# A change to a kernel

A Trainium2 kernel in Tile. Each change is traced through the code before it is run; then its result is given, and at the end why.

## The inputs

From the reference program:

~~~python
D_MODEL = 1024
BATCH = 1
SEQ = 512
DEPTH = 1
GLA_HEADS = 4
GLA_DK = 128
GLA_DV = 128
GLA_RANK = 16
GLA_TAU = 16.0
GLA_CHUNK = 64
CONV_CH = D_MODEL // 2
CONV_K = 3
SWA_Q_HEADS = 8
SWA_KV_HEADS = 2
SWA_HEAD_DIM = 64
SWA_WINDOW = 128
D_FF = 2816
FFN_CONV_K = 3
N_BRANCH = 3
EPS = 1e-6
MIX_SIZES = (
    GLA_HEADS * GLA_DK,
    GLA_HEADS * GLA_DK,
    GLA_HEADS * GLA_DV,
    GLA_HEADS * GLA_DV,
    GLA_RANK,
    CONV_CH,
    CONV_CH,
    CONV_CH,
    SWA_Q_HEADS * SWA_HEAD_DIM,
    SWA_KV_HEADS * SWA_HEAD_DIM,
    SWA_KV_HEADS * SWA_HEAD_DIM,
    N_BRANCH * D_MODEL,
)
D_IN_TOTAL = sum(MIX_SIZES)
DEPTH_2 = 2
ATTN_HEADS = 8
ATTN_HEAD_DIM = 64
ATTN_WIDTH = ATTN_HEADS * ATTN_HEAD_DIM
IDX_HEADS = 4
IDX_HEAD_DIM = 64
MAX_TOPK = 256
Q_BLOCK = 128
HGRN_HEADS = 4
HGRN_KEY_DIM = 128
HGRN_VAL_DIM = 128
HGRN_F_WIDTH = HGRN_HEADS * HGRN_KEY_DIM
HGRN_WIDTH = HGRN_HEADS * HGRN_VAL_DIM
HGRN_CHUNK = 64
D_FF_2 = -(-8 * D_MODEL // (3 * 256)) * 256
def setup_inputs(seed=0):
    out = dict(first_inputs(seed))
    for name, value in second_inputs(seed + 1).items():
        if name != "x":
            out[name + "_2"] = value
    return out
def setup_inputs(seed=0):
    import zlib
    import numpy as np
    out = dict(_drawn_inputs(seed))
    spreads = {}
    factors = {'gla_b_alpha': 8.0,
     'gla_norm_g': 7.172,
     'swa_sinks': 8.0,
     'g_ffn': 3.686,
     'norm_mix_2': 5.458,
     'norm_ffn_2': 4.767,
     'q_norm_2': 8.0,
     'k_norm_2': 8.0,
     'hgrn_norm_2': 8.0,
     'hgrn_lower_bound_2': 6.152}
    for name, (base, spread) in spreads.items():
        noise = np.random.default_rng([zlib.crc32(name.encode()), seed]).standard_normal(out[name].shape)
        drawn = base * np.exp(spread * noise) if base else spread * noise
        out[name] = __import__('jax').numpy.asarray(drawn.astype(out[name].dtype))
    for name, factor in factors.items():
        out[name] = (out[name] * factor).astype(out[name].dtype)
    return out
~~~

## The kernel

This version passes the check below. Parts that the changes do not touch are left out, as marked.

~~~python
import math
from contextlib import ExitStack
import numpy as np
import concourse.bass as bass
import concourse.tile as tile
from concourse import mybir
from concourse._compat import with_exitstack
F32 = mybir.dt.float32
F32R = mybir.dt.float32r
I32 = mybir.dt.int32
U8 = mybir.dt.uint8
AF = mybir.ActivationFunctionType
OP = mybir.AluOpType
AX = mybir.AxisListType
P = 128
T = 512
NT = 4
KD = 8
KF = 22
EPS = 1e-6
NEG = -1e30
UNSEEN = -2e38
TAKEN = -3e38
VEC = {}
# ... lines 25 to 30 left out
NVEC = _n
CST = {}
# ... lines 33 to 36 left out
NCST = _n
LEVELS = (32, 16, 8, 4, 2, 1)
def constants():
    c = np.zeros((P, NCST), np.float32)
    def put(name, a):
        c[:, CST[name][0]:CST[name][1]] = a
    i = np.arange(P)[:, None]
    j = np.arange(P)[None, :]
    put("ident", i == j)
    put("inv", np.float32(10000.0) ** (-np.arange(0, 64, 2, dtype=np.float32) / np.float32(64)))
    k = np.arange(2 * P)[None, :]
    dist = P + i - k
# ... lines 49 to 52 left out
    for h in LEVELS:
        n = np.repeat(np.arange(64 // h), h)[None, :]
        m.append((i // (2 * h) == n) & (i % (2 * h) < h))
    return c, np.concatenate(m, axis=1).astype(np.float32)
class Builder:
    def __init__(self, ctx, tc, A):
        self.tc = tc
        self.nc = tc.nc
        self.A = A
        pool = lambda name, **kw: ctx.enter_context(tc.tile_pool(name=name, **kw))
        self.cp = pool("consts", bufs=1)
        self.hp = pool("resid", bufs=1)
        self.wp = pool("weights", bufs=3)
        self.xp = pool("acts", bufs=1)
        self.bp = pool("work", bufs=1)
        self.sp = pool("small", bufs=1)
        self.pp = pool("psum", bufs=4, space=bass.MemoryType.PSUM)
        self.count = 0
        self.mixing()
        self.dbg = {}
    def t(self, name, dtype=F32, shape=None):
        return self.bp.tile(shape or [P, T], dtype, name=name, tag="t", bufs=self.NB)
    NB = 45
    NU = 8
    def mixing(self):
        self.lows = [self.nc.gpsimd, self.nc.gpsimd, self.nc.vector]
    def feeding(self):
        self.lows = [self.nc.vector]
    def u(self, name, dtype=F32, shape=None):
        return self.bp.tile(shape or [P, T], dtype, name=name, tag="u", bufs=self.NU)
    def small(self, name, n, bufs=3, dtype=F32):
        return self.sp.tile([P, n], dtype, name=name, tag=f"s{n}_{name}", bufs=bufs)
    def mm(self, shape=None):
        return self.pp.tile(shape or [P, T], F32, name="mm", tag="mm", bufs=3)
    def at(self, shape=None):
        return self.pp.tile(shape or [P, T], F32, name="at", tag="at", bufs=5)
    def vec(self, name, i=0):
        a = VEC[name][0] + i
        return self.vecs[:, a:a + 1]
    def cst(self, name):
        a, b = CST[name]
        return self.csts[:, a:b]
    def mul(self, out, a, b, pool=False):
        (self.nc.gpsimd if pool else self.nc.vector).tensor_tensor(out, a, b, op=OP.mult)
    def weights(self, src, n):
        nc = self.nc
        with self.tc.high_priority():
            raw = self.wp.tile([P, n, P], F32, name="wraw", tag="wraw", bufs=3)
            nc.sync.dma_start(raw, src)
            wh = self.wp.tile([P, n, P], F32R, name="whi", tag="whi", bufs=3)
            wl = self.wp.tile([P, n, P], F32R, name="wlo", tag="wlo", bufs=3)
            nc.scalar.copy(wh, raw)
            eng = self.lows[self.count % len(self.lows)]
            self.count += 1
            eng.tensor_tensor(wl, raw, wh.bitcast(F32), op=OP.subtract)
        return wh, wl
    def accumulate(self, ps, w, xs, first=True, last=True):
        wh, wl = w
        n = len(xs)
        for i, (xh, xl) in enumerate(xs):
            self.nc.tensor.matmul(ps, wl[:, i, :], xh, start=first and i == 0, stop=False)
            self.nc.tensor.matmul(ps, wh[:, i, :], xl, start=False, stop=False)
            self.nc.tensor.matmul(ps, wh[:, i, :], xh, start=False, stop=last and i == n - 1)
    def project(self, src, X):
        w = self.first if self.first is not None else self.weights(src, len(X))
        self.first = None
        ps = self.mm()
        self.accumulate(ps, w, X)
        return ps
    def evict(self, out, ps, other=None, scale=None):
        with self.tc.high_priority():
            other = self.rstd if other is None else other
            if scale is None:
                self.nc.vector.tensor_tensor(out, ps, other, op=OP.mult)
            else:
                self.nc.vector.scalar_tensor_tensor(out, ps, scale, other, op0=OP.mult, op1=OP.mult)
        return out
    def project_long(self, src, X):
        ps = self.mm()
        n = len(X)
        for k in range(0, n, 8):
            e = min(k + 8, n)
            self.accumulate(ps, self.weights(src[:, k:e, :], e - k), X[k:e], first=k == 0, last=e == n)
        return ps
    def split(self, x, name, pool=False):
        hi = self.t(name + "h", F32R)
        lo = self.t(name + "l", F32R)
        self.nc.scalar.copy(hi, x)
        (self.nc.gpsimd if pool else self.nc.vector).tensor_sub(lo, x, hi.bitcast(F32))
        return hi, lo
    def scaled(self, ps, name, pool=None):
        o = self.t(name)
        self.evict(o, ps)
        return o
    def rsqrt(self, v, n):
        nc = self.nc
        y = self.small("rsq_y", n)
        w = self.small("rsq_w", n)
        nc.vector.tensor_scalar(y.bitcast(I32), v.bitcast(I32), -0.5, 1597463007.0, op0=OP.mult, op1=OP.add)
        for _ in range(3):
            nc.vector.tensor_tensor(w, v, y, op=OP.mult)
            nc.vector.scalar_tensor_tensor(w, w, -0.5, y, op0=OP.mult, op1=OP.mult)
            nc.vector.scalar_tensor_tensor(y, w, 1.5, y, op0=OP.add, op1=OP.mult)
        return y
    def transpose4(self, src, dst, idx=None):
        ps = self.at([P, NT, P])
        for t in range(NT):
            self.nc.tensor.transpose(ps[:, t, :], src[:, t * P:(t + 1) * P], self.ident)
        if dst is not None:
            self.nc.scalar.copy(dst, ps)
        return ps
    def sum_squares(self, pieces):
        ps = self.at([P, NT, 2])
        n = len(pieces)
        for t in range(NT):
            for i, a in enumerate(pieces):
                self.nc.tensor.matmul(ps[:, t, :], a[:, t * P:(t + 1) * P], self.ones[:, 0:2],
                                      start=i == 0, stop=i == n - 1)
        return ps[:, :, 0]
    def broadcast(self, col, name):
        nc = self.nc
        dg = self.u("diag", shape=[P, NT, P])
        for t in range(NT):
            nc.vector.tensor_scalar(dg[:, t, :], self.ident, col[:, t:t + 1], None, op0=OP.mult)
        ps = self.at()
        nc.tensor.matmul(ps, self.ones, dg.rearrange("p t q -> p (t q)"), start=True, stop=True)
        o = self.u(name) if name == "rstd1" else self.xp.tile([P, T], F32, name=name, tag="rstd", bufs=1)
        nc.scalar.copy(o, ps)
        return o
    def squares(self, h, acc, d, name):
        nc = self.nc
        if d == 0:
            nc.scalar.activation(acc, h, AF.Square)
            return None
        sq = self.u("sq")
        nc.scalar.activation(sq, h, AF.Square)
        if d < KD - 1:
            nc.gpsimd.tensor_tensor(acc, acc, sq, op=OP.add)
            return None
        return sq
    def make_x(self, d, h, g):
        nc = self.nc
        hi = self.xp.tile([P, T], F32R, name="xh", tag="xh", bufs=KD)
        lo = self.xp.tile([P, T], F32R, name="xl", tag="xl", bufs=KD)
        nc.scalar.activation(hi, h, AF.Copy, scale=g)
        nc.vector.scalar_tensor_tensor(lo, h, g, hi.bitcast(F32), op0=OP.mult, op1=OP.subtract)
        return hi, lo
    def normed(self, gname, update):
        nc = self.nc
        acc = self.u("acc")
        X = []
# ... lines 204 to 212 left out
    def normed_twice(self, g1, g2, update):
        nc = self.nc
        acc = self.u("acc")
        acc2 = self.u("acc2")
        X = []
# ... lines 218 to 241 left out
    def setup(self):
        nc, A, cp = self.nc, self.A, self.cp
        self.vecs = cp.tile([P, NVEC], F32, name="vecs")
        self.csts = cp.tile([P, NCST], F32, name="csts")
        self.ident = self.cst("ident")
        self.ones = cp.tile([P, P], F32, name="ones")
        self.h = [self.hp.tile([P, T], F32, name=f"h{d}") for d in range(KD)]
# ... lines 249 to 256 left out
    def late_setup(self):
        nc, A, cp = self.nc, self.A, self.cp
        self.masks = cp.tile([P, NT * 640], U8, name="masks")
        for a, n in ((0, P), (P, P)) + tuple((2 * P + 64 * i, 64) for i in range(6)):
            if a in (0, 2 * P):
                m = self.u("mask")
                b, w = a, min(2 * P if a == 0 else 6 * 64, T)
                nc.sync.dma_start(m[:, 0:w], A["masks"][:, a:a + w])
            nc.vector.tensor_copy(self.masks[:, NT * a:NT * (a + n)].rearrange("p (t c) -> p t c", t=NT),
                                  m[:, None, a - b:a - b + n].to_broadcast([P, NT, n]))
        self.pos = cp.tile([P, NT], I32, name="pos")
        nc.sync.dma_start(self.pos, A["pos"])
        self.sink = cp.tile([P, 8], F32, name="sink")
        nc.sync.dma_start(self.sink, A["rows"][:, 512:520])
    def log_sigmoid(self, x, name):
        nc = self.nc
        a = self.u(name + "a")
        nc.scalar.activation(a, x, AF.Abs)
        nc.scalar.activation(a, a, AF.Sigmoid)
        nc.scalar.activation(a, a, AF.Ln)
        o = self.t(name)
        nc.vector.scalar_tensor_tensor(o, x, 0.0, a, op0=OP.min, op1=OP.add)
        return o
    def chunk(self, ap, n=NT):
        return ap.rearrange("p (n c) -> p n c", n=n)
    def level(self, B, q, k, h, escale):
# ... lines 283 to 285 left out
        D = self.u("lvd")
# ... lines 287 to 291 left out
        X = self.u("lvx")
# ... lines 293 to 298 left out
    def level64(self, B, q, k, escale, AT):
        nc = self.nc
        X = self.level(B, q, k, 64, escale)
        ps = self.at([P, NT, 64])
        for t in range(NT):
            nc.tensor.matmul(ps[0:64, t, :], X[:, t * P:t * P + 64], X[:, t * P + 64:(t + 1) * P],
                             start=True, stop=True)
        nc.vector.tensor_copy(self.chunk(AT)[0:64, :, 64:P], ps[0:64])
    def recurrence(self, B, q, k, v, AT, escale, gcols, gate, name):
        nc = self.nc
        E = self.u("rE")
# ... lines 310 to 314 left out
        D = self.u("rD")
# ... lines 316 to 325 left out
        S = self.u("rS", shape=[P, NT - 1, P])
# ... lines 327 to 338 left out
        nc.vector.reduce_sum(ss, sq, axis=AX.X)
        nc.vector.tensor_scalar(ss, ss, 1.0 / P, EPS, op0=OP.mult, op1=OP.add)
        r = self.rsqrt(ss, NT)
        on = self.u("ron", shape=[P, NT, P])
# ... lines 343 to 347 left out
    def gla_head(self, B, q, k, v, gate, name):
        nc = self.nc
        AT = self.t("AT")
        nc.gpsimd.memset(AT, 0.0)
        n = 8
        D = self.u("gD")
        nc.vector.tensor_tensor(self.chunk(D, n), self.chunk(B, n),
                                self.chunk(B, n)[:, :, 31:32].to_broadcast([P, n, 64]), op=OP.subtract)
        E = self.u("gE")
# ... lines 357 to 366 left out
    def hgrn_head(self, B, q, k, v, gate, name):
        nc = self.nc
        AT = self.t("AT")
        nc.gpsimd.memset(AT, 0.0)
        ps = self.at([P, NT, P])
        for t in range(NT):
            nc.tensor.matmul(ps[:, t, :], k[:, t * P:(t + 1) * P], q[:, t * P:(t + 1) * P], start=True, stop=True)
        nc.vector.copy_predicated(AT, self.masks[:, T:2 * T], ps.rearrange("p n c -> p (n c)"))
        self.level64(B, q, k, 1.0, AT)
        for i, h in enumerate(LEVELS):
            X = self.level(B, q, k, h, 1.0)
            ps = self.at([P, NT, 64])
            m = 64 // h
            for t in range(NT):
                rhs = X[:, t * P:(t + 1) * P].rearrange("p (n s r) -> p n s r", n=m, s=2)[:, :, 1, :]
                nc.tensor.matmul(ps[:, t, :].rearrange("p (n r) -> p n r", n=m), X[:, t * P:(t + 1) * P], rhs,
                                 start=True, stop=True)
            n = T // (2 * h)
            out = AT.rearrange("p (n s r) -> p n s r", n=n, s=2)[:, :, 1, :]
            mk = self.masks[:, 2 * T + i * 256:2 * T + (i + 1) * 256].rearrange("p (n r) -> p n r", n=n)
            nc.vector.copy_predicated(out, mk, ps.rearrange("p t (n r) -> p (t n) r", n=m))
        return self.recurrence(B, q, k, v, AT, 1.0, None, gate, name)
    def scan(self, x, name):
        o = self.t(name)
        for t in range(NT):
            c = slice(t * P, (t + 1) * P)
            self.nc.vector.tensor_tensor_scan(o[:, c], self.ones, x[:, c], 0.0, op0=OP.mult, op1=OP.add)
        return o
    def tokens(self, ps, name):
        nc = self.nc
        d = self.u(name + "d")
        self.evict(d, ps)
        o = self.t(name, shape=[P, NT, P])
        self.transpose4(d, o)
        return o
    def probs_to_out(self, heads, den, vs, name):
        nc = self.nc
    def first_mix(self, X):
        nc, A = self.nc, self.A
        W = A["w_in"]
        it = iter(range(W.shape[0]))
        proj = lambda: self.project(W[next(it)], X)
        self.late_setup()
        sq = [self.evict(self.t("sq"), proj(), scale=0.125) for _ in range(4)]
        sk = self.scaled(proj(), "sk")
        sv = self.tokens(proj(), "sv")
        bias = [self.t("alibi", shape=[P, 2, 2 * P]) for _ in range(4)]
        for m in range(4):
            for s in range(2):
                nc.gpsimd.tensor_scalar(bias[m][:, s, :], self.cst("dist"), 2.0 ** -(2 * m + s + 1), None, op0=OP.mult)
        nsink = self.cp.tile([P, 8], F32, name="nsink")
        sink = self.sink
        nc.vector.tensor_scalar(nsink, sink, -1.0, None, op0=OP.mult)
        oT = [[self.t("so") for _ in range(4)] for _ in range(1)][0]
        for n in range(NT):
            w = P if n == 0 else 2 * P
            nm = self.small("nm", 8)
            Ls = {}
            for m2 in (0, 2):
                ps = [self.at([P, 2, 2 * P]) for _ in range(2)]
                L = [self.u("sL", shape=[P, 2, 2 * P]) for _ in range(2)]
                for m in range(2):
                    for s in range(2):
                        r = slice(64 * s, 64 * s + 64)
                        nc.tensor.matmul(ps[s][:, m, 0:w], sq[m2 + m][r, n * P:(n + 1) * P],
                                         sk[r, (n + 1) * P - w:(n + 1) * P], start=True, stop=True)
                for m in range(2):
                    for s in range(2):
                        hd = m2 + m + 4 * s
                        Ls[hd] = L[s][:, m, 0:w]
                        nc.vector.tensor_tensor_reduce(Ls[hd], ps[s][:, m, 0:w], bias[hd // 2][:, hd % 2, 2 * P - w:],
                                                       -1.0, 3e38, op0=OP.add, op1=OP.min, accum_out=nm[:, hd:hd + 1])
            nc.vector.tensor_tensor(nm, nm, nsink, op=OP.min)
            den = self.small("den", 8)
            es = self.small("es", 8)
            nc.vector.tensor_tensor(es, nm, sink, op=OP.add)
            nc.scalar.activation(es, es, AF.Exp)
            o = self.at([P, 8, 64])
            for h2 in range(0, 8, 2):
                pt = self.at([P, 2, 2, P])
                for s in range(2):
                    hd = h2 + s
                    nc.scalar.activation(Ls[hd], Ls[hd], AF.Exp, scale=-1.0,
                                         bias=nm[:, hd:hd + 1], accum_out=den[:, hd:hd + 1])
                    for kb in range(w // P):
                        nc.tensor.transpose(pt[:, s, kb, :], Ls[hd][:, kb * P:(kb + 1) * P], self.ident)
                PT = self.u("sPT", shape=[P, 2, 2, P])
                nc.scalar.copy(PT[:, :, 0:w // P, :], pt[:, :, 0:w // P, :])
                for s in range(2):
                    hd = h2 + s
                    for kb in range(w // P):
                        nc.tensor.matmul(o[:, hd, :], PT[:, s, kb, :],
# ... lines 459 to 461 left out
            nc.vector.reciprocal(den, den)
            on = self.u("son", shape=[P, 8, 64])
            nc.vector.tensor_tensor(on, o, den[:, :, None].to_broadcast([P, 8, 64]), op=OP.mult)
            ps = self.transpose4(on.rearrange("p n c -> p (n c)"), None)
            for m in range(4):
                nc.scalar.copy(oT[m][:, n * P:(n + 1) * P], ps[:, m, :])
        yswa = [self.split(oT[m], "ys") for m in range(4)]
        self.dump("yswa", [a for a, b in yswa])
        walpha = self.t("walpha")[0:16, :]
        nc.sync.dma_start(walpha, A["walpha"])
        ga = self.evict(self.t("ga"), proj())
        B, ygla = [], []
        for hd in range(4):
            ps = self.at()
            nc.tensor.matmul(ps, walpha[:, hd * P:(hd + 1) * P], ga[0:16, :], start=True, stop=True)
            x = self.u("alpha")
            nc.vector.tensor_scalar(x, ps, self.vec("b_alpha", hd), None, op0=OP.add)
            B.append(self.scan(self.log_sigmoid(x, "loga"), f"B{hd}"))
        for hd in range(4):
            k = self.scaled(proj(), "gk")
            q = self.evict(self.t("gq"), proj(), scale=128 ** -0.5)
            v = self.tokens(proj(), "gv")
            g = self.scaled(proj(), "gr")
            nc.scalar.activation(g, g, AF.Silu)
            nc.gpsimd.tensor_scalar(g, g, self.vec("gla_g", hd), None, op0=OP.mult)
            ygla.append(self.gla_head(B[hd], q, k, v, g, "yg"))
        self.dump("ygla", [a for a, b in ygla])
        yconv = []
        for c in range(4):
            cx = self.u("cx")
            self.evict(cx, proj())
            cc = self.u("cc")
            self.evict(cc, proj())
            nc.gpsimd.tensor_tensor(cc, cc, cx, op=OP.mult)
            y = self.conv(cc, [self.vec("conv_w", 4 * i + c) for i in range(3)], self.u("cy"))
            cb = self.u("cb")
            self.evict(cb, proj())
            nc.gpsimd.tensor_tensor(y, y, cb, op=OP.mult)
            yconv.append(self.split(y, "yc"))
        self.dump("yconv", [a for a, b in yconv])
        M = self.merge(W, it, X, A["w_mo"], [ygla, yconv, yswa], 5)
        return M
    def conv(self, x, w, y):
        nc = self.nc
        nc.scalar.activation(y, x, AF.Copy, scale=w[2])
        nc.vector.scalar_tensor_tensor(y[:, 1:], x[:, :T - 1], w[1], y[:, 1:], op0=OP.mult, op1=OP.add)
        nc.vector.scalar_tensor_tensor(y[:, 2:], x[:, :T - 2], w[0], y[:, 2:], op0=OP.mult, op1=OP.add)
        return y
    def gates(self, W, it, X, n):
        G = []
        for i in range(n):
            g = self.evict(self.t("gate"), self.project(W[next(it)], X))
            self.nc.scalar.activation(g, g, AF.Sigmoid)
            G.append(g)
        return G
    def merge(self, W, it, X, WO, ys, ahead):
        nc = self.nc
        n = len(ys)
        G = [self.gates(W, it, X, n) for _ in range(ahead)]
        M = []
        for m in range(KD):
            if m + ahead < KD:
                G.append(self.gates(W, it, X, n))
            for i in range(n):
                self.evict(G[m][i], self.project(WO[m, i], ys[i]), G[m][i])
            for i in range(1, n):
                nc.gpsimd.tensor_tensor(G[m][0], G[m][0], G[m][i], op=OP.add)
            M.append(self.split(G[m][0], "mg"))
        return M
    def residual(self, src, X):
        def update(d):
            ps = self.project_long(src[d], X)
            with self.tc.high_priority():
                self.nc.vector.tensor_tensor(self.h[d], self.h[d], ps, op=OP.add)
        return update
    def first_ffn(self, X):
        nc, W = self.nc, self.A["w_up"]
        acts = []
        for j in range(KF):
            ab = []
            for s in range(2):
                y = self.u("up")
                self.evict(y, self.project(W[2 * j + s], X))
                ab.append(self.conv(y, [self.vec("ffn_conv", 44 * i + KF * s + j) for i in range(3)],
                                    self.u("cy") if s else self.u("cy")))
            nc.scalar.activation(ab[0], ab[0], AF.Silu)
            nc.gpsimd.tensor_tensor(ab[0], ab[0], ab[1], op=OP.mult)
            acts.append(self.split(ab[0], "act"))
        return acts
    def second_ffn(self, l, X):
        nc, W = self.nc, self.A["w_ffn_in"][l]
        acts = []
        for j in range(KF):
            g = self.u("fg")
            self.evict(g, self.project(W[2 * j], X))
            nc.scalar.activation(g, g, AF.Silu)
            nc.gpsimd.tensor_tensor(g, g, self.rstd, op=OP.mult)
            a = self.u("act")
            self.evict(a, self.project(W[2 * j + 1], X), g)
            acts.append(self.split(a, "act"))
        return acts
    def rope_tables(self):
        nc, cp = self.nc, self.cp
        posf = cp.tile([P, NT], F32, name="posf")
        nc.vector.tensor_copy(posf, self.pos)
        self.cos2 = cp.tile([P, NT, 64], F32, name="cos2")
        self.sin2 = cp.tile([P, NT, 64], F32, name="sin2")
        ang = self.u("ang")[:, 0:P]
        n = self.u("angn")[:, 0:P]
        r = self.u("angr")[:, 0:P]
        for t in range(NT):
            nc.vector.tensor_scalar(ang[:, t * 32:(t + 1) * 32], self.cst("inv"), posf[:, t:t + 1], None, op0=OP.mult)
        big = 1.5 * 2.0 ** 23
        two_pi = 2 * math.pi
        c1 = 6.28125
        c2 = float(np.round((two_pi - c1) * 2.0 ** 21) / 2.0 ** 21)
        c3 = two_pi - c1 - c2
        r3 = r.rearrange("p (t j) -> p t j", t=NT)
        for turn in (0.0, 0.25):
            nc.vector.tensor_scalar(n, ang, 1.0 / two_pi, turn, op0=OP.mult, op1=OP.add)
            nc.vector.tensor_scalar(n, n, big, None, op0=OP.add)
            nc.vector.tensor_scalar(n, n, -big, None, op0=OP.add)
            nc.vector.scalar_tensor_tensor(r, n, -c1, ang, op0=OP.mult, op1=OP.add)
            nc.vector.scalar_tensor_tensor(r, n, -c2, r, op0=OP.mult, op1=OP.add)
            nc.vector.scalar_tensor_tensor(r, n, -c3, r, op0=OP.mult, op1=OP.add)
            if turn:
                nc.vector.tensor_scalar(r, r, math.pi / 2, None, op0=OP.add)
            nc.vector.tensor_scalar(r, r, 3.1415925, -3.1415925, op0=OP.min, op1=OP.max)
            nc.scalar.activation(r, r, AF.Sin)
            if turn:
                nc.vector.tensor_copy(self.cos2[:, :, 0:32], r3)
                nc.vector.tensor_copy(self.cos2[:, :, 32:64], r3)
            else:
                nc.vector.tensor_scalar(self.sin2[:, :, 0:32], r3, -1.0, None, op0=OP.mult)
                nc.vector.tensor_copy(self.sin2[:, :, 32:64], r3)
    def bounds(self):
# ... lines 598 to 600 left out
        c = lambda name: self.cp.tile([P, 4], F32, name=name)
# ... lines 602 to 621 left out
    def rope(self, x, C, S, heads, out):
        nc = self.nc
        xv = x.rearrange("p (h d) -> p h d", d=64)
        o = self.u("rope1", shape=[P, heads, 64])
        o2 = self.u("rope2", shape=[P, heads, 64])
        b = lambda a, n: a[:, None, :].to_broadcast([P, heads, n])
        nc.gpsimd.tensor_tensor(o, xv, b(C, 64), op=OP.mult)
        nc.vector.tensor_tensor(o2[:, :, 0:32], xv[:, :, 32:64], b(S[:, 0:32], 32), op=OP.mult)
        nc.vector.tensor_tensor(o2[:, :, 32:64], xv[:, :, 0:32], b(S[:, 32:64], 32), op=OP.mult)
        nc.gpsimd.tensor_tensor(out, o, o2, op=OP.add)
    def attention_inputs(self, proj, table, name):
        nc = self.nc
        d = [self.scaled(proj(), name + "d") for _ in range(4)]
        xs = []
        ss = self.small(name + "ss", 32, bufs=2)
        for t in range(NT):
            ps = self.at()
            for m in range(4):
                nc.tensor.transpose(ps[:, m * P:(m + 1) * P], d[m][:, t * P:(t + 1) * P], self.ident)
# ... lines 641 to 643 left out
            nc.scalar.activation(sq, ps.rearrange("p (h d) -> p h d", d=64), AF.Square)
            nc.vector.reduce_sum(ss[:, t * 8:(t + 1) * 8], sq, axis=AX.X)
            xs.append(x)
        nc.vector.tensor_scalar(ss, ss, 1.0 / 64, EPS, op0=OP.mult, op1=OP.add)
        r = self.rsqrt(ss, 32)
        outs = []
        for t in range(NT):
            o = self.u("aro", shape=[P, 8, 64])
            self.rope(xs[t], table[0][:, t, :], table[1][:, t, :], 8, o)
            nc.vector.tensor_tensor(o, o, r[:, t * 8:(t + 1) * 8, None].to_broadcast([P, 8, 64]), op=OP.mult)
            ps = self.transpose4(o.rearrange("p h d -> p (h d)"), None)
            outs.append(ps)
            yield t, ps
    def second_mix(self, l, X):
        nc, A = self.nc, self.A
        W = A["w_in2"][l]
        it = iter(range(W.shape[0]))
        proj = lambda: self.project(W[next(it)], X)
        tabs = []
        rows = self.u("rows")
        nc.sync.dma_start(rows[:, 0:256], A["rows"][:, l * 256:(l + 1) * 256])
        for s, sc in ((0, 0.125), (1, 1.0)):
            base = s * 128
            C = self.sp.tile([P, NT, 64], F32, name="tabC", tag=f"tabC{s}", bufs=1)
            S = self.sp.tile([P, NT, 64], F32, name="tabS", tag=f"tabS{s}", bufs=1)
            g = rows[:, base:base + 64]
            gs = rows[:, base + 64:base + 128]
            nc.vector.scalar_tensor_tensor(C, self.cos2, sc, g[:, None, :].to_broadcast([P, NT, 64]), op0=OP.mult, op1=OP.mult)
            nc.vector.scalar_tensor_tensor(S, self.sin2, sc, gs[:, None, :].to_broadcast([P, NT, 64]), op0=OP.mult, op1=OP.mult)
            tabs.append((C, S))
        idx = [self.scaled(proj(), "idx") for _ in range(3)]
        ikT = self.t("ikT")
        iqT = [self.t("iqT", shape=[P, 2, P]) for _ in range(NT)]
        iw = self.small("iw", 16, bufs=2)
        for t in range(NT):
            ps = self.at([P, 3, P])
            for m in range(3):
                nc.tensor.transpose(ps[:, m, :], idx[m][:, t * P:(t + 1) * P], self.ident)
# ... lines 682 to 686 left out
            self.rope(xf[:, 0:320], self.cos2[:, t, :], self.sin2[:, t, :], 5, o[:, 0:5, :])
            nc.gpsimd.tensor_copy(o[:, 5, :], o[:, 4, :])
            of = o.rearrange("p h d -> p (h d)")
            ps = self.at([P, 3, P])
            for m in range(3):
                nc.tensor.transpose(ps[:, m, :], of[:, m * P:(m + 1) * P], self.ident)
# ... lines 693 to 727 left out
        av = [self.tokens(proj(), "av") for _ in range(4)]
        oT = [self.t("ao") for _ in range(4)]
        for i in range(NT):
            w = (i + 1) * P
            o = self.at([P, 8, 64])
            den = self.small("aden", 8)
            nm = self.small("anm", 8)
            for hd in range(8):
                r = slice(64 * (hd % 2), 64 * (hd % 2) + 64)
                ps = self.at()
                nc.tensor.matmul(ps[:, 0:w], qT[i][r, hd // 2, :], kT[hd // 2][r, 0:w], start=True, stop=True)
                L = self.u("aL")
                nc.vector.tensor_tensor_reduce(L[:, 0:w], ps[:, 0:w], bias[i][:, 0:w], -1.0, 3e38,
                                               op0=OP.add, op1=OP.min, accum_out=nm[:, hd:hd + 1])
                nc.scalar.activation(L[:, 0:w], L[:, 0:w], AF.Exp, scale=-1.0, bias=nm[:, hd:hd + 1],
                                     accum_out=den[:, hd:hd + 1])
                pt = self.at([P, NT, P])
                for kb in range(i + 1):
                    nc.tensor.transpose(pt[:, kb, :], L[:, kb * P:(kb + 1) * P], self.ident)
                PT = self.u("aPT", shape=[P, NT, P])
# ... lines 748 to 751 left out
            nc.vector.reciprocal(den, den)
            on = self.u("aon", shape=[P, 8, 64])
            nc.vector.tensor_tensor(on, o, den[:, :, None].to_broadcast([P, 8, 64]), op=OP.mult)
            ps = self.transpose4(on.rearrange("p n c -> p (n c)"), None)
            for m in range(4):
                nc.scalar.copy(oT[m][:, i * P:(i + 1) * P], ps[:, m, :])
        yattn = [self.split(oT[m], "ya") for m in range(4)]
        self.dump(f"yattn{l}", [a for a, b in yattn])
        yh = []
        for hd in range(4):
            x = self.evict(self.u("hf"), proj())
            k = self.t("hk")
            nc.scalar.activation(k, x, AF.Sigmoid, scale=-1.0)
            lf = self.log_sigmoid(x, "hlf")
            if l:
# ... lines 767 to 771 left out
                nc.scalar.activation(d, d, AF.Abs)
                nc.scalar.activation(d, d, AF.Sigmoid)
                nc.scalar.activation(d, d, AF.Ln)
                nc.gpsimd.tensor_tensor(lf, lf, d, op=OP.subtract)
            B = self.scan(lf, "hB")
            q = self.scaled(proj(), "hq")
            nc.scalar.activation(q, q, AF.Silu)
            v = self.tokens(proj(), "hv")
            g = self.scaled(proj(), "hg")
            nc.scalar.activation(g, g, AF.Silu)
            nc.gpsimd.tensor_scalar(g, g, self.vec("hgrn_norm", l), None, op0=OP.mult)
            yh.append(self.hgrn_head(B, q, k, v, g, "yh"))
        self.dump(f"yh{l}", [a for a, b in yh])
        return self.merge(W, it, X, A["w_po"][l], [yattn, yh], 8)
    def dump(self, name, tiles):
        if name in self.dbg:
            for i, a in enumerate(tiles):
                self.nc.sync.dma_start(self.dbg[name][i], a.bitcast(F32) if a.dtype != F32 else a)
    def build(self, out):
        nc, A = self.nc, self.A
        self.setup()
        X = self.normed("g_mix", lambda d: None)
        M = self.first_mix(X)
        X = self.normed("g_ffn", self.residual(A["w_o"], M))
# ... lines 796 to 798 left out
        self.feeding()
        acts = self.first_ffn(X)
        X = self.normed_twice("g_final", "norm_mix0", self.residual(A["w_down"], acts))
        self.dump("h2", self.h)
        for l in range(2):
            self.mixing()
            M = self.second_mix(l, X)
            X = self.normed(f"norm_ffn{l}", self.residual(A["w_out"][l], M))
            self.dump(f"h3{l}", self.h)
            self.feeding()
            acts = self.second_ffn(l, X)
            up = self.residual(A["w_ffn_out"][l], acts)
            if l == 0:
                X = self.normed("norm_mix1", up)
            else:
                for d in range(KD):
                    up(d)
                    nc.sync.dma_start(out[d], self.h[d])
@with_exitstack
def model(ctx: ExitStack, tc: tile.TileContext, A, out, dbg=None):
    b = Builder(ctx, tc, A)
    b.dbg = dbg or {}
    b.build(out)
def column_tiles(w):
    k, n = w.shape
    return np.ascontiguousarray(w.reshape(k // P, P, n // P, P).transpose(2, 1, 0, 3))
def lay_out(x, g_mix, w_in, gla_w_alpha, gla_b_alpha, gla_norm_g, conv_w, swa_sinks, w_gla_o, w_conv_o,
            w_swa_o, w_o, g_ffn, w_up, ffn_conv_w, w_down, g_final, positions_2, w_in_2, w_proj_attn_2,
            w_proj_hgrn_2, w_out_2, norm_mix_2, norm_ffn_2, q_norm_2, k_norm_2, hgrn_norm_2,
            hgrn_lower_bound_2, w_ffn_in_2, w_ffn_out_2):
    a = {}
    a["xT"] = np.ascontiguousarray(x[0].T.reshape(KD, P, T))
    w = w_in[0]
    off = np.cumsum([0, 512, 512, 512, 512, 16, 512, 512, 512, 512, 128, 128, 3072])
    gq, gk, gv, gr, ga, cx, cb, cc, sq, sk, sv, gates = [w[:, off[i]:off[i + 1]] for i in range(12)]
    pad = lambda z: np.concatenate([z, np.zeros((z.shape[0], -z.shape[1] % P), z.dtype)], axis=1)
    heads = sq.reshape(1024, 2, 4, 64).transpose(0, 2, 1, 3).reshape(1024, 512)
    part = lambda z, i: z[:, i * P:(i + 1) * P]
    cols = [heads, sk, sv, pad(ga)] + [part(z, i) for i in range(4) for z in (gk, gq, gv, gr)]
    for c in range(4):
        cols += [part(cx, c), part(cc, c), part(cb, c)]
    for m in range(KD):
        cols += [part(gates, KD * i + m) for i in range(3)]
    a["w_in"] = column_tiles(np.concatenate(cols, axis=1))
    a["w_mo"] = np.ascontiguousarray(np.stack([column_tiles(z[0]) for z in (w_gla_o, w_conv_o, w_swa_o)], axis=1))
    a["w_o"] = column_tiles(w_o[0])
    pairs = lambda z: column_tiles(z).reshape(2, KF, P, KD, P).transpose(1, 0, 2, 3, 4).reshape(2 * KF, P, KD, P)
    a["w_up"] = np.ascontiguousarray(pairs(w_up[0]))
    a["w_down"] = column_tiles(w_down[0])
    off = np.cumsum([0, 512, 512, 512, 256, 64, 4, 512, 512, 512, 512, 1024, 1024])
    ws = []
    for l in range(2):
        w = w_in_2[l]
        aq, ak, av, iq, ik, iw, hq, hf, hi, hg, ga, gb = [w[:, off[i]:off[i + 1]] for i in range(12)]
        cols = [iq, pad(np.concatenate([ik, iw], axis=1))]
        cols += [ak, aq, av] + [part(z, i) for i in range(4) for z in (hf, hq, hi, hg)]
        for m in range(KD):
            cols += [part(ga, m), part(gb, m)]
        ws.append(column_tiles(np.concatenate(cols, axis=1)))
    a["w_in2"] = np.stack(ws)
    a["w_po"] = np.stack([np.stack([column_tiles(w_proj_attn_2[l]), column_tiles(w_proj_hgrn_2[l])], axis=1)
                          for l in range(2)])
    a["w_out"] = np.stack([column_tiles(w_out_2[l]) for l in range(2)])
    a["w_ffn_in"] = np.stack([pairs(w_ffn_in_2[l]) for l in range(2)])
    a["w_ffn_out"] = np.stack([column_tiles(w_ffn_out_2[l]) for l in range(2)])
    cols = lambda z: z.reshape(-1, P).T
    a["vecs"] = np.concatenate([cols(z) for z in (
        g_mix[0], g_ffn[0], g_final, norm_mix_2[0], norm_mix_2[1], norm_ffn_2[0], norm_ffn_2[1], gla_b_alpha[0],
        gla_norm_g[0], conv_w[0], ffn_conv_w[0], hgrn_norm_2, hgrn_lower_bound_2[0], hgrn_lower_bound_2[1])], axis=1)
    rows = []
    for l in range(2):
        for z in (q_norm_2[l], k_norm_2[l]):
            rows += [z, z[32:], z[:32]]
    a["rows"] = np.repeat(np.concatenate(rows + [swa_sinks[0]])[None, :], P, axis=0)
    a["walpha"] = gla_w_alpha[0]
    a["pos"] = positions_2.reshape(NT, P).T
    a["csts"], a["masks"] = constants()
    return {k: np.ascontiguousarray(z) for k, z in a.items()}
def kernel(**inputs):
    import concourse.bacc as _bacc
    from concourse.bass_utils import run_bass_kernel_spmd as _run
    arrays = lay_out(**{k: np.asarray(z) for k, z in inputs.items()})
    nc = _bacc.Bacc("TRN2", target_bir_lowering=False, num_devices=1)
    A = {k: nc.dram_tensor(f"in_{k}", z.shape, mybir.dt.from_np(z.dtype), kind="ExternalInput").ap()
         for k, z in arrays.items()}
    out = nc.dram_tensor("out_0", (KD, P, T), F32, kind="ExternalOutput").ap()
    with tile.TileContext(nc) as tc:
        model(tc, A, out)
    r = _run(nc, [{f"in_{k}": z for k, z in arrays.items()}], core_ids=[0])
    y = r.results[0]["out_0"].reshape(KD * P, T)
    return np.ascontiguousarray(y.T)[None]
~~~

## The check

Each version is built for the chip and then run in the instruction-level simulator with its race detector on. The run must end, and the outputs must be finite and agree with the reference within bounds. A version can fail by a data race, a semaphore race, a deadlock, NaN or inf, wrong values, a read of memory that it has not written, or a refusal by the build. The simulator fills memory that was never written with NaN and refuses most reads of bytes that still belong to an earlier tile. Tile gives a tile its slot at its first write; tiles of one tag take their slots in the order in which the code first writes them, while other ready work may be reordered; a deadlock over slots is found when the kernel is built. The race detector takes semaphore waits and drains, with what follows from them, as order. Queue order serves between TensorE's matmuls and transposes, except in the row-tile case below; on another engine it does not order a compute instruction's write after an earlier compute instruction's read, whatever the distance. It also counts as data races, when nothing orders them, two engines on one PSUM bank and 32-partition quadrant, reads included; two matmuls from different row tiles of one tiling mode into one bank and quadrant; and two Pool instructions in which different Q7 cores both read or both write the same 16 partitions, the cores being counted from each operand's start partition. A wait on an engine's compute instruction covers its earlier compute instructions. Most reads of SBUF or PSUM bytes last written under another tensor's name are refused, padding included.

## Change 1, to the kernel above

~~~diff
--- before.py
+++ after.py
@@ -1,5 +1,5 @@
 import math
-from contextlib import ExitStack
+from contextlib import ExitStack, contextmanager
 import numpy as np
 import concourse.bass as bass
 import concourse.tile as tile
@@ -68,24 +68,30 @@
         self.sp = pool("small", bufs=1)
         self.pp = pool("psum", bufs=4, space=bass.MemoryType.PSUM)
         self.count = 0
+        self.lane = "h"
         self.mixing()
         self.dbg = {}
     def t(self, name, dtype=F32, shape=None):
-        return self.bp.tile(shape or [P, T], dtype, name=name, tag="t", bufs=self.NB)
-    NB = 45
-    NU = 8
+        return self.bp.tile(shape or [P, T], dtype, name=name, tag="t", bufs=self.SLOTS["t"])
+    SLOTS = {"t": 41, "h": 6, "a": 6}
+    BANKS = {"h": 2, "a": 3}
+    @contextmanager
+    def on(self, lane):
+        old, self.lane = self.lane, lane
+        yield
+        self.lane = old
     def mixing(self):
         self.lows = [self.nc.gpsimd, self.nc.gpsimd, self.nc.vector]
     def feeding(self):
         self.lows = [self.nc.vector]
     def u(self, name, dtype=F32, shape=None):
-        return self.bp.tile(shape or [P, T], dtype, name=name, tag="u", bufs=self.NU)
+        return self.bp.tile(shape or [P, T], dtype, name=name, tag="u" + self.lane, bufs=self.SLOTS[self.lane])
     def small(self, name, n, bufs=3, dtype=F32):
         return self.sp.tile([P, n], dtype, name=name, tag=f"s{n}_{name}", bufs=bufs)
     def mm(self, shape=None):
         return self.pp.tile(shape or [P, T], F32, name="mm", tag="mm", bufs=3)
     def at(self, shape=None):
-        return self.pp.tile(shape or [P, T], F32, name="at", tag="at", bufs=5)
+        return self.pp.tile(shape or [P, T], F32, name="at", tag="p" + self.lane, bufs=self.BANKS[self.lane])
     def vec(self, name, i=0):
         a = VEC[name][0] + i
         return self.vecs[:, a:a + 1]
@@ -134,9 +140,10 @@
             e = min(k + 8, n)
             self.accumulate(ps, self.weights(src[:, k:e, :], e - k), X[k:e], first=k == 0, last=e == n)
         return ps
-    def split(self, x, name, pool=False):
-        hi = self.t(name + "h", F32R)
-        lo = self.t(name + "l", F32R)
+    def split(self, x, name, pool=False, alloc=None):
+        alloc = alloc or self.t
+        hi = alloc(name + "h", F32R)
+        lo = alloc(name + "l", F32R)
         self.nc.scalar.copy(hi, x)
         (self.nc.gpsimd if pool else self.nc.vector).tensor_sub(lo, x, hi.bitcast(F32))
         return hi, lo
@@ -401,11 +408,8 @@
         return o
     def probs_to_out(self, heads, den, vs, name):
         nc = self.nc
-    def first_mix(self, X):
+    def swa(self, proj):
         nc, A = self.nc, self.A
-        W = A["w_in"]
-        it = iter(range(W.shape[0]))
-        proj = lambda: self.project(W[next(it)], X)
         self.late_setup()
         sq = [self.evict(self.t("sq"), proj(), scale=0.125) for _ in range(4)]
         sk = self.scaled(proj(), "sk")
@@ -436,13 +440,15 @@
                         Ls[hd] = L[s][:, m, 0:w]
                         nc.vector.tensor_tensor_reduce(Ls[hd], ps[s][:, m, 0:w], bias[hd // 2][:, hd % 2, 2 * P - w:],
                                                        -1.0, 3e38, op0=OP.add, op1=OP.min, accum_out=nm[:, hd:hd + 1])
-            nc.vector.tensor_tensor(nm, nm, nsink, op=OP.min)
+                for s in range(2):
+                    pr = slice(m2 + 4 * s, m2 + 4 * s + 2)
+                    nc.vector.tensor_tensor(nm[:, pr], nm[:, pr], nsink[:, pr], op=OP.min)
             den = self.small("den", 8)
             es = self.small("es", 8)
             nc.vector.tensor_tensor(es, nm, sink, op=OP.add)
             nc.scalar.activation(es, es, AF.Exp)
             o = self.at([P, 8, 64])
-            for h2 in range(0, 8, 2):
+            for h2 in (0, 4, 2, 6):
                 pt = self.at([P, 2, 2, P])
                 for s in range(2):
                     hd = h2 + s
@@ -465,7 +471,14 @@
             ps = self.transpose4(on.rearrange("p n c -> p (n c)"), None)
             for m in range(4):
                 nc.scalar.copy(oT[m][:, n * P:(n + 1) * P], ps[:, m, :])
-        yswa = [self.split(oT[m], "ys") for m in range(4)]
+        return [self.split(oT[m], "ys") for m in range(4)]
+    def first_mix(self, X):
+        nc, A = self.nc, self.A
+        W = A["w_in"]
+        it = iter(range(W.shape[0]))
+        proj = lambda: self.project(W[next(it)], X)
+        with self.on("a"):
+            yswa = self.swa(proj)
         self.dump("yswa", [a for a, b in yswa])
         walpha = self.t("walpha")[0:16, :]
         nc.sync.dma_start(walpha, A["walpha"])
@@ -534,6 +547,11 @@
             with self.tc.high_priority():
                 self.nc.vector.tensor_tensor(self.h[d], self.h[d], ps, op=OP.add)
         return update
+    def act(self, j, x):
+        if j < KF - 2:
+            return self.split(x, "act")
+        with self.on("a"):
+            return self.split(x, "act", alloc=self.u)
     def first_ffn(self, X):
         nc, W = self.nc, self.A["w_up"]
         acts = []
@@ -546,7 +564,7 @@
                                     self.u("cy") if s else self.u("cy")))
             nc.scalar.activation(ab[0], ab[0], AF.Silu)
             nc.gpsimd.tensor_tensor(ab[0], ab[0], ab[1], op=OP.mult)
-            acts.append(self.split(ab[0], "act"))
+            acts.append(self.act(j, ab[0]))
         return acts
     def second_ffn(self, l, X):
         nc, W = self.nc, self.A["w_ffn_in"][l]
@@ -558,7 +576,7 @@
             nc.gpsimd.tensor_tensor(g, g, self.rstd, op=OP.mult)
             a = self.u("act")
             self.evict(a, self.project(W[2 * j + 1], X), g)
-            acts.append(self.split(a, "act"))
+            acts.append(self.act(j, a))
         return acts
     def rope_tables(self):
         nc, cp = self.nc, self.cp
@@ -654,11 +672,8 @@
             ps = self.transpose4(o.rearrange("p h d -> p (h d)"), None)
             outs.append(ps)
             yield t, ps
-    def second_mix(self, l, X):
+    def dsa(self, l, proj):
         nc, A = self.nc, self.A
-        W = A["w_in2"][l]
-        it = iter(range(W.shape[0]))
-        proj = lambda: self.project(W[next(it)], X)
         tabs = []
         rows = self.u("rows")
         nc.sync.dma_start(rows[:, 0:256], A["rows"][:, l * 256:(l + 1) * 256])
@@ -755,7 +770,14 @@
             ps = self.transpose4(on.rearrange("p n c -> p (n c)"), None)
             for m in range(4):
                 nc.scalar.copy(oT[m][:, i * P:(i + 1) * P], ps[:, m, :])
-        yattn = [self.split(oT[m], "ya") for m in range(4)]
+        return [self.split(oT[m], "ya") for m in range(4)]
+    def second_mix(self, l, X):
+        nc, A = self.nc, self.A
+        W = A["w_in2"][l]
+        it = iter(range(W.shape[0]))
+        proj = lambda: self.project(W[next(it)], X)
+        with self.on("a"):
+            yattn = self.dsa(l, proj)
         self.dump(f"yattn{l}", [a for a, b in yattn])
         yh = []
         for hd in range(4):
~~~

### Trace

1. The diff, in order.
 - Imports: `contextmanager` is added.
 - Constructor and `SLOTS`: tag "t" goes from 45 slots to 41. Tag "u" (8) becomes "uh" (6) and "ua" (6).
 - `BANKS`: PSUM tag "at" (5) becomes "ph" (2) and "pa" (3). "mm" keeps 3.
 - `on`: swaps `self.lane` around a block.
 - `split`: takes an allocator.
 - `first_mix` is cut into `swa` and the rest; `swa` runs in lane "a".
 - In `swa`: the `min` against `nsink` is done per pair of heads, and the head pairs run in the order 0, 4, 2, 6.
 - `act`: the last two activation pairs of each FFN go to "ua".
 - `second_mix` is cut into `dsa` (lane "a") and the rest.

2. Space. Each t or u slot is a [128, 512] fp32 tile of 2 KiB per partition. Before: 45 + 8 = 53 slots. After: 41 + 6 + 6 = 53, so SBUF does not grow. PSUM needs 3 + 2 + 3 = 8 banks, the eight 2 KiB banks per partition that the Trainium skill's PSUM page gives. All fit.

3. `swa`, lane "a", SBUF slots. Per block n: two `sL` tiles for m2 = 0, two for m2 = 2, then `sPT` four times, then `son`. The four `sL` occupy 4 of 6 slots and the first two `sPT` take the other 2. Does the third `sPT` stall? Pair h2=0 ends the use of the first L[0] and h2=4 that of the first L[1], and each PT is freed after its matmuls, so slots come back in order. `son` follows likewise. The first-trip mask loads in `late_setup` also use "ua", but each mask dies after its copies.

4. `swa`, banks. Two score tiles per m2 use 2 of 3 "pa" banks. Later `o` holds one and `pt` rotates over the other two; `transpose4` takes one after `pt` is done. In the printed inner loop of `dsa`, `o`, `ps` and `pt` fit in the 3; `ps` is freed by the reduce and the next head proceeds.

5. The split minimum. `pr = slice(m2 + 4 * s, m2 + 4 * s + 2)` gives 0:2, 4:6, then 2:4, 6:8. The reduces for m2 = 0 write columns hd = m + 4s = 0, 1, 4, 5, and those for m2 = 2 write 2, 3, 6, 7. So every column is written before its min, and `es` reads all 8 afterwards. The operands are SBUF fp32 [128, 2] on VectorE, in place element by element, and are legal. The head order only permutes writes to disjoint `o[:, hd, :]` and `den` columns. Values are unchanged.

6. `act`. j = 0..19 take 20 × 2 = 40 of 41 t slots; j = 20, 21 take 4 of 6 "ua" slots. The FFN's own `up`, `cy`, `fg` tiles stay in lane "h", because `on` is entered only around the split. The mixing's M pairs (16 t tiles) are released by the residual that precedes the FFN. So 40 fits where 44 needed 45 before; this hunk is what lets the t count drop.

7. Does anything else need more than 41 t slots? Second mixing: `merge(..., [yattn, yh], 8)`. Inputs are 8 + 8 = 16 t tiles and gates 8 × 2 = 16, making 32. At m = 0 the split adds 2, giving 34; G[0] then frees 2. Every later m repeats 34. This fits.

8. First mixing: `self.merge(W, it, X, A["w_mo"], [ygla, yconv, yswa], 5)`. Each list has four (hi, lo) pairs, all read by `self.project(WO[m, i], ys[i])` for every m up to 7. `yconv` and `yswa` come from `split` with the default `self.t`. The allocation for `ygla` lies in `recurrence`, partly left out, though its results are used as pairs and `split` is the printed maker of them. That is 24 t tiles, live to the end of merge. Gates before the loop: `[self.gates(W, it, X, n) for _ in range(ahead)]` = 5 × 3 = 15, total 39.

9. m = 0: `if m + ahead < KD` is 5 < 8, so three more gates are asked for: 24 + 18 = 42. With 41 slots the 18th gate has none. Does that alone stop? Its projection has filled one "mm" bank, held until the evict. The other two "mm" banks can carry the three WO products of m = 0 in turn: their evicts write G[0][i], which already have slots, so that ready work may go ahead. Then `tensor_tensor(G[m][0], G[m][0], G[m][i], op=OP.add)` for i = 1 frees G[0][1], and the 18th gate takes that slot. This first shortage can be passed.

10. Next, `M.append(self.split(G[m][0], "mg"))`. The i = 2 add frees G[0][2]. Live now: 24 inputs + G[0][0] + 15 gates of G[1]..G[5] = 40. `hi` takes slot 41. `lo` is written by `tensor_sub(lo, x, hi.bitcast(F32))`, where x is G[0][0], so x and hi must both be live at that write. That needs 42 tiles and 41 exist. With 45 the corresponding peak was 24 + 18 + 2 = 44, which agrees with the passing constant.

11. Can any later work free a t slot? The 24 inputs are read again at m = 1..7. G[2]..G[5] are further off. G[1] would be freed by m = 1's adds, but the code first calls `gates` for G[6], as 1 + 5 < 8. Its three projections come first in tag "mm" and fill all 3 banks; their evicts write new t tiles, which come after `lo` in tag order and so have no slot. The WO projections of m = 1 need "mm" banks behind those three. Hence G[1] is never consumed, no bank is freed, and `lo` waits for ever. `high_priority` around evict gives an instruction no slot and cannot break the ring.

12. Remaining places. `self.lane` is set before first use. Code outside `on` uses "uh" with 6: the FFN uses `up` and `cy` for two halves (4 at most), and the conv part uses `cx`, `cc`, `cy`, `cb` (4 at most). `gla_head`, `level` and `recurrence` are partly left out, so their peaks in "uh" and in the 2 "ph" banks cannot be counted. `hgrn_head` holds one `ps` at a time. `attention_inputs` is a generator and `dsa` is partly left out as well; its peaks are open.

13. Weighing. The first mixing's merge needs a 42nd t slot while every holder waits on work behind it. This follows from counts and does not depend on the schedule; only the hidden allocation of `ygla` leaves a remainder. A race or wrong values would require a run, and a slot cycle is found at build. No operand rule is broken and space fits, so the forecast is a deadlock over tag "t" at `lo` of m = 0 in `merge`.

Verdict before the run: it deadlocks (chance of passing: 4 in 100).

### Result

The version deadlocked.

~~~text
DeadlockException: Deadlock detected!
Tile mgl_2958 (needed by I-2960, InstTensorTensor from kernel.py::148) is waiting for a slot of tag 't' of pool 'work' (bufs=41); all of that tag's slots are held by gate_2283, gate_2385, gate_2419, gate_2453, gate_2487, gate_2521, gate_2555, gate_2589, gate_2623, gate_2657, gate_2691, gate_2725, gate_2759, gate_2793, gate_2827, gate_2861, mgh_2957, ych_1952, ych_2061, ych_2170, ych_2279, ycl_1953, ycl_2062, ycl_2171, ycl_2280, ygh_1144, ygh_1377, ygh_1610, ygh_1843, ygl_1145, ygl_1378, ygl_1611, ygl_1844, ysh_804, ysh_808, ysh_812, ysh_816, ysl_805, ysl_809, ysl_813, ysl_817.
Tile mm_3069 (needed by I-3070, InstMatmult from kernel.py::119) is waiting for a slot of tag 'mm' (without tag= or offset=, a tile's tag is its name) of pool 'psum' (bufs=3); all of that tag's slots are held by mm_2968, mm_3002, mm_3036.
Tile whi_3132 (needed by I-3134, InstTensorCopy from kernel.py::110) is waiting for a slot of tag 'whi' (without tag= or offset=, a tile's tag is its name) of pool 'weights' (bufs=3); all of that tag's slots are held by whi_3065, whi_3085, whi_3105.
Tile wraw_3231 (needed by I-3232, InstDMACopy from kernel.py::107) is waiting for a slot of tag 'wraw' (without tag= or offset=, a tile's tag is its name) of pool 'weights' (bufs=3); all of that tag's slots are held by wraw_3130, wraw_3164, wraw_3198.
If the tiles on a line above must be live at the same time, raise bufs= for their tag or give some of them another tag.
  line 907, in kernel: with tile.TileContext(nc) as tc:
~~~

## Trying a fix

Steps 10 and 11 found it: `mgl_2958` is `lo` at m = 0; its 41 holders are sixteen gates, `mgh_2957` and 24 inputs, while `mm_2968`, `mm_3002` and `mm_3036` are G[6]'s stuck projections. Early merged pairs need slots outside "t"; "ua" has six, idle after `swa`.

~~~diff
--- before.py
+++ after.py
@@ -540,5 +540,6 @@
             for i in range(1, n):
                 nc.gpsimd.tensor_tensor(G[m][0], G[m][0], G[m][i], op=OP.add)
-            M.append(self.split(G[m][0], "mg"))
+            with self.on("a"):
+                M.append(self.split(G[m][0], "mg", alloc=self.u if m < 3 else None))
         return M
     def residual(self, src, X):
~~~

For m = 0, 1, 2 tag "t" reaches 24 + 18 = 42; one gate waits until the adds free two, then 39 remain. Later splits peak at 39. Three pairs fill "ua" exactly and end in the residual, before `act` needs four. Space is unchanged. The main risk is a deadlock this one hid: `attention_inputs` may keep four `x` beside `aro`, `rope1` and `rope2` in six "ua" slots, if the left-out lines allocate them there. Chance of passing: 70 in 100.

The patched version passed the check.

The run confirms that the build orders every tile and the check passes; the patched version was not run on a chip. The try could not count the slots that the left-out lines of `attention_inputs` use; the pass shows that they cause no deadlock with six "ua" slots. "then 39 remain" is early: the adds leave 40, and 39 follows the split. The patch cures the fault and keeps the change and `ahead`, but gives up "ua" slots from merge to residual. At each of m = 0, 1 and 2 the last of the three gates asked for still waits for a slot, and the i = 1 add alone frees one for it; it need not wait "until the adds free two".

## Why change 1 failed

The deciding rule, given with the check, is that tiles of one tag are first written in code order, so a newer gate cannot take a slot ahead of the waiting `lo`. Slots come back only through m = 1's adds, and `if m + ahead < KD` queues three more gates before them, whose projections hold all three "mm" banks that the output products of m = 1 need.

Before the change, 45 slots covered the demand at m = 0 (42) and at m = 1 (44). At m = 2 it was 24 + 4 + 16 + 2 = 46, one too many. No gates are asked for at m = 3, so its output products found "mm" banks, its adds freed slots and `lo` could follow.

On a chip. The build stops while the instructions are being ordered, so no program exists and nothing reaches a chip.

The trace in hindsight. Steps 8 to 11 decided it and name the very tile and ring that the message shows.

Step 6, "44 needed 45 before", is false: the 44 activation tiles of the FFN need 44 slots. Its "this hunk is what lets the t count drop" holds for the FFN only, since the first merge still did not fit in 41.

Step 7, "giving 34", is false: the i = 1 add frees `G[0][1]` before the split, so the peak is 33, and the later trips up to m = 6 repeat 33.

Step 10, "24 + 18 + 2 = 44, which agrees with the passing constant", is false. At m = 0 both adds precede the split, so the peak is 42. The demand is highest at m = 2, where it is above 45.

Step 8's guess about `ygla` is settled: `ygh` and `ygl` hold "t" slots. The lane peaks that step 12 left open were not counted, but the patched version keeps 6, 6, 2 and 3 and passed, so they cause no deadlock.

To carry over. When a change lowers `bufs` of a tag, recount every phase that uses the tag, including both halves of a split while its source is live. Then check whether the work that would free a slot is queued behind newer tiles of that tag or of a PSUM tag.
